# Two-layer forward pass with gated mixers, routed experts, attention and feed-forward

A Trainium2 kernel in raw Bass, and a series of changes to it. Each change is traced through the code, then its result is given.

The kernel keeps a 256-token activation in `xT` and runs eleven stages over it, among them `mixer_ab`, `moe`, `mixer_rglru`, `ffn` and `mixer2`. PE does the matmuls into eight PSUM banks, ACT and DVE evacuate and transform them, and SP streams weights through two rings of six slots. Ordering is explicit: each `Engine` counts on its own semaphore the finished instructions that went through `done`, `done` returns a `Ticket`, and `wait` turns tickets into `wait_ge` thresholds that include the rates of the open loops. `make` builds the program twice, so that the second build knows the loop rates and marks found by the first. In `moe` the experts are served 32 tokens at a time, and further passes run under `nc.If` when the largest token count exceeds what has been served.

## The inputs

The reference program's inputs, by name, type and shape:

~~~text
x: float32 [1, 256, 1024]
norm_mix_g: float32 [2, 1024]
norm_ffn_g: float32 [2, 1024]
norm_final_g: float32 [1024]
ab_w_in: float32 [1, 1024, 2560]
a_ln_g: float32 [1, 512]
a_ws: float32 [1, 4, 128, 128]
a_ws_b: float32 [1, 4, 128]
b_conv_w: float32 [1, 3, 512]
ab_w_out: float32 [1, 1024, 1024]
c_w_in: float32 [1, 1024, 2048]
c_conv_w: float32 [1, 4, 1024]
c_conv_b: float32 [1, 1024]
c_w_a: float32 [1, 8, 128, 128]
c_b_a: float32 [1, 1024]
c_w_x: float32 [1, 8, 128, 128]
c_b_x: float32 [1, 1024]
c_lambda: float32 [1, 1024]
c_w_out: float32 [1, 1024, 1024]
moe_w_rg: float32 [2, 1024, 4]
moe_b_rg: float32 [2, 4]
moe_w_re: float32 [2, 1024, 32]
moe_b_re: float32 [2, 32]
moe_w_gate: float32 [2, 32, 1024, 512]
moe_w_up: float32 [2, 32, 1024, 512]
moe_w_down: float32 [2, 32, 512, 1024]
ln_ffn1_2: float32 [2, 1024]
w_ffn1_gu_2: float32 [2, 1024, 5632]
w_ffn1_down_2: float32 [2, 2816, 1024]
ln_mix_2: float32 [2, 1024]
w_in_2: float32 [2, 1024, 3328]
pool_w_2: float32 [2, 4, 128, 128]
pool_scale_2: float32 [2, 512]
w_pool_branch_2: float32 [2, 512, 1024]
q_norm_2: float32 [2, 64]
k_norm_2: float32 [2, 64]
sinks_2: float32 [2, 8]
w_attn_branch_2: float32 [2, 512, 1024]
w_out_2: float32 [2, 1024, 1024]
ln_ffn2_2: float32 [2, 1024]
w_ffn2_gu_2: float32 [2, 1024, 5632]
w_ffn2_down_2: float32 [2, 2816, 1024]
~~~

## The kernel

This version passes the check below. Parts that the changes do not touch are left out, as marked.

~~~python
from contextlib import ExitStack, contextmanager
import numpy as np
import concourse.bass as bass
from concourse import mybir
from concourse.alu_op_type import AluOpType as ALU
F32 = mybir.dt.float32
I32 = mybir.dt.int32
BF16 = mybir.dt.bfloat16
ACTF = mybir.ActivationFunctionType
X = mybir.AxisListType.X
P = 128
D = 1024
KD = D // P
T = 256
TT = T // P
EPS = 1e-6
D_A = 512
NA = D_A // P
N_GROUPS, PER_GROUP = 4, 8
N_EXP = N_GROUPS * PER_GROUP
D_EXP = 512
FE = D_EXP // P
CAP = 32
QUAD = P // CAP
QUADS = N_EXP // QUAD
D_FF = 2816
GF = 2
N_GRP = D_FF // P // GF
HD = 64
N_Q, N_KV = 8, 2
N_HEADS = N_Q + N_KV
WINDOWS = (2, 4, 8, 16)
EDGE = max(WINDOWS)
ROT = HD // 4
NEG = -1e30
RING = 6
CHUNK = 256
RING_F = KD * CHUNK
EXP_F = KD * D_EXP
WORK_F = 8320
def constant_table():
# ... lines 42 to 45 left out
    parts.append(("iota", np.tile(np.arange(CAP, dtype=np.float64), (P, 1))))
    parts.append(("rank_g", np.tile(N_GROUPS - np.arange(N_GROUPS), (P, 1))))
    parts.append(("rank_e", np.tile(N_EXP - np.arange(N_EXP), (P, 1))))
# ... lines 49 to 55 left out
    parts.append(("rcount", np.tile(cnt.reshape(1, -1), (P, 1))))
# ... lines 57 to 64 left out
def small_layout():
    cols = [("norm_mix_g", 2 * KD), ("norm_ffn_g", 2 * KD), ("norm_final_g", KD),
            ("b_conv_w", 3 * NA), ("c_conv_w", 4 * KD), ("c_conv_b", KD), ("c_b_a", KD),
            ("c_b_x", KD), ("c_lambda", KD), ("ln_ffn1_2", 2 * KD), ("ln_mix_2", 2 * KD),
            ("ln_ffn2_2", 2 * KD), ("pool_scale_2", 2 * 4),
            ("a_ln_g", D_A), ("a_ws_b", NA * P), ("moe_b", 2 * (N_GROUPS + N_EXP)),
            ("q_norm_2", 2 * HD), ("k_norm_2", 2 * HD), ("sinks_2", 2 * N_Q)]
    where, at = {}, 0
    for name, n in cols:
        where[name] = (at, n)
        at += n
    return where, at
class Counter:
    def __init__(self, name, sem, step):
        self.name, self.sem, self.step, self.const = name, sem, step, 0
class Ticket:
    def __init__(self, counter, const, loops):
        self.counter, self.const, self.loops = counter, const, loops
class Loop:
    def __init__(self, prog, name, n):
        self.prog, self.name, self.n, self.open = prog, name, n, True
        self.entry = {}
    def rate(self, counter):
        return self.prog.rates.get((self.name, counter.name), 0)
    def mark(self, name, ticket):
        self.prog.new_marks[(self.name, name)] = ticket.const - self.entry.get(ticket.counter.name, 0)
        assert ticket.loops[-1] is self
    def last_time(self, name, counter):
        off = self.prog.marks.get((self.name, name), 0)
        c = self.entry.get(counter.name, 0) + off - self.rate(counter)
        return Ticket(counter, c, tuple(self.prog.loops))
class Program:
    def __init__(self, nc, rates, marks):
        self.nc, self.rates, self.marks = nc, rates, marks
        self.new_rates, self.new_marks = {}, {}
        self.loops, self.counters, self.engines = [], [], []
        self.turns = nc.alloc_semaphore("turns")
    def counter(self, name, step=1):
        c = Counter(name, self.nc.alloc_semaphore(name), step)
        self.counters.append(c)
        return c
    def now(self, counter):
        return Ticket(counter, counter.const, tuple(self.loops))
    @contextmanager
    def loop(self, name, n):
        lp = Loop(self, name, n)
        lp.entry = {c.name: c.const for c in self.counters}
        with self.nc.Fori(0, n) as i:
            lp.i = i
            self.loops.append(lp)
            yield lp
            self.loops.pop()
            for e in self.engines:
                e.seen = {k: v for k, v in e.seen.items() if lp not in k[1]}
        lp.open = False
        for c in self.counters:
            per = c.const - lp.entry.get(c.name, 0)
            self.new_rates[(name, c.name)] = per
            c.const += (n - 1) * per
class Engine:
    def __init__(self, prog, e, name):
        self.prog, self.e, self.name, self.seen = prog, e, name, {}
        self.count = prog.counter(name)
        prog.engines.append(self)
    def wait(self, *tickets):
        for t in tickets:
            if t is None:
                continue
            if isinstance(t, (list, tuple)):
                self.wait(*t)
                continue
            const, live = t.const, []
            for lp in t.loops:
                if lp.open:
                    live.append(lp)
                else:
                    const += (lp.n - 1) * lp.rate(t.counter)
            if const <= 0 and not live:
                continue
            key = (t.counter, tuple(live))
            if self.seen.get(key, -1) >= const:
                continue
            self.seen[key] = const
            value = const
            for lp in live:
                if lp.rate(t.counter):
                    value = value + lp.i * lp.rate(t.counter)
            self.e.wait_ge(t.counter.sem, value)
    def done(self, instruction):
        instruction.then_inc(self.count.sem, 1)
        self.count.const += 1
        return self.prog.now(self.count)
    def then(self, instruction):
        t = self.done(instruction)
        self.wait(t)
        return t
    def last(self):
        return self.prog.now(self.count)
    def step(self):
        self.e.sem_inc(self.prog.turns, 1)
class Buffer:
    def __init__(self, ap=None):
        self.ap, self.ready, self.free = ap, None, None
def build(nc, a, out, rates=None, marks=None, upto=None):
    pr = Program(nc, rates or {}, marks or {})
    PE, ACT, DVE, POOL, SP = (Engine(pr, e, n) for e, n in (
# ... lines 171 to 174 left out
    def sb(name, cols, dt=F32):
        return nc.alloc_sbuf_tensor(name, [P, cols], dt)
# ... lines 177 to 180 left out
    def C(name):
        return consts[:, cw[name][0]:cw[name][0] + cw[name][1]]
    def S(name, at=0, n=None):
        c0, width = sw[name]
        return small[:, c0 + at:c0 + at + (width - at if n is None else n)]
# ... lines 186 to 194 left out
    ps = nc.alloc_psum_tensor("ps", [P, 8, 512], F32)
    bank = [Buffer(ps[:, b, :]) for b in range(8)]
    x_state, h_state, work_state = Buffer(xT), Buffer(hT), Buffer()
    once = {}
    def load(name, dst, src, eng=SP):
        c = once.get(name) or pr.counter("ld_" + name, 16)
        once[name] = c
        eng.e.dma_start(dst, src).then_inc(c.sem, 16)
        c.const += 16
        return pr.now(c)
# ... lines 205 to 210 left out
    def dense_load(s, pieces):
        for dst, src in pieces(dense_ring[s]):
            nc.sync.dma_start(dst, src).then_inc(slot_count[s].sem, 16)
            slot_count[s].const += 16
    def queue_stage(chunks):
        for j, c in enumerate(chunks):
            slot_queue[j % RING].append(c)
    def dense_release(s, ticket):
        if slot_queue[s]:
            SP.wait(ticket)
            dense_load(s, slot_queue[s].pop(0))
    def dense_ready(engine, s):
        engine.wait(pr.now(slot_count[s]))
    def cols(w, c0, n=CHUNK, k=KD):
        def pieces(buf):
            return [(buf[:, 0:k * n].rearrange("p (k n) -> p k n", k=k),
                     w[:, c0:c0 + n].rearrange("(k p) n -> p k n", p=P))]
        return pieces
    def rows(w, r):
        def pieces(buf):
            src = w[bass.ds(r * GF * P, GF * P), :]
            return [(buf[:, 0:GF * D].rearrange("p (f n) -> p f n", f=GF),
                     src.rearrange("(f p) n -> p f n", p=P))]
        return pieces
    def cols_at(w, g, base):
        def pieces(buf):
            src = w[:, bass.ds(g * CHUNK + base, CHUNK)]
            return [(buf[:, :].rearrange("p (k n) -> p k n", k=KD),
                     src.rearrange("(k p) n -> p k n", p=P))]
        return pieces
    exp_count = [pr.counter(f"expert{s}_loaded", 16) for s in range(RING)]
    def expert_piece(layer, pair, s):
        e, m = pair * 2 + s % 2, s // 2
        w = a[("moe_w_gate", "moe_w_up", "moe_w_down")[m]]
        src = w[bass.ds(e + layer * N_EXP, 1), :, :].rearrange("o (k p) n -> p (o k) n", p=P)
        return expert_ring[s].rearrange("p (k n) -> p k n", k=KD if m < 2 else FE), src
    def expert_load(layer, pair, s, counts=None):
        c = (counts or exp_count)[s]
        nc.sync.dma_start(*expert_piece(layer, pair, s)).then_inc(c.sem, 16)
        c.const += 16
    ffn_w = [(a["w_ffn1_gu_2"], a["w_ffn1_down_2"]), (a["w_ffn2_gu_2"], a["w_ffn2_down_2"])]
    def ffn_chunks(layer, which):
        gu, dn = (w[layer] for w in ffn_w[which])
        first = []
        for g in range(2):
            first += [cols_at(gu, g, 0), cols_at(gu, g, D_FF), rows(dn, g)]
        return first
# ... lines 258 to 262 left out
        def pool_w(buf):
            return [(buf[:, 0:4 * P].rearrange("p (g d) -> p g d", g=4),
                     a["pool_w_2"][layer].rearrange("g c d -> c g d"))]
        def attn_rows(c0):
            def pieces(buf):
                v = buf[:, :].rearrange("p (j n) -> p j n", j=4)
                return [(v[g * HD:(g + 1) * HD, :, :],
                         wa[g * 4 * HD:(g + 1) * 4 * HD, c0:c0 + 512].rearrange("(j c) n -> c j n", c=HD))
                        for g in range(2)]
            return pieces
# ... lines 273 to 280 left out
    def lru_w(w):
        return lambda buf: [(buf[:, 0:KD * P].rearrange("p (h d) -> p h d", h=KD),
                             w.rearrange("h c d -> c h d"))]
# ... lines 284 to 301 left out
    PE.wait(z_ready)
    def copy_out(engine, dst, src):
        return engine.done(nc.scalar.copy(dst, src) if engine is ACT else nc.vector.tensor_copy(dst, src))
    def transpose_block(src_of, dst, n, bank0, width=P, engines=(ACT, DVE)):
        tickets = []
        for b in range((n + 3) // 4):
# ... lines 308 to 314 left out
            e.wait(t)
            buf.free = copy_out(e, dst[:, 4 * b * P:(4 * b + m) * P], buf.ap[:, 0:m * P])
            tickets.append(buf.free)
        return tickets
    def flat(ap):
        return ap.rearrange("p k t -> p (k t)")
    def rms_norm(gain):
# ... lines 322 to 324 left out
        for q in range(4):
            t = ACT.done(nc.scalar.activation(hT[:, 2 * q:2 * q + 2, :], xT[:, 2 * q:2 * q + 2, :], ACTF.Square))
            PE.wait(t)
            for k in (2 * q, 2 * q + 1):
# ... lines 329 to 332 left out
        ACT.wait(t)
        t = ACT.done(nc.scalar.activation(rinv[:, :], rinv[:, :], ACTF.Sqrt))
        DVE.wait(t)
        DVE.then(nc.vector.reciprocal(rinv[:, :], rinv[:, :]))
# ... lines 337 to 340 left out
    def project(n_chunks, rhs, nk, evacuate, bank_of, tiles=2, rhs_ready=None):
        for j in range(n_chunks):
# ... lines 343 to 356 left out
            evacuate(j, bufs, t)
    def add_to_x(scale=None):
        def evacuate(j, bufs, t):
            DVE.wait(t)
            xs = flat(xT)[:, j * 2 * T:(j + 1) * 2 * T]
            if scale is None:
                ins = nc.vector.tensor_tensor(xs, bufs[0].ap, xs, ALU.add)
            else:
                ins = nc.vector.scalar_tensor_tensor(xs, bufs[0].ap, scale, xs, ALU.mult, ALU.add)
            bufs[0].free = x_state.ready = DVE.done(ins)
        return evacuate
# ... lines 368 to 384 left out
    def mixer_ab():
        def tile(at, n, w=T):
            return work[:, at:at + n * w].rearrange("p (k t) -> p k t", k=n)
        yT = tile(0, KD)
        v_tok = tile(2048, TT, D_A)
        PAD = 2
# ... lines 391 to 400 left out
        PE.wait(t)
        ws_done = transpose_block(lambda h: ws_rows[:, h, :], flat(wsT), NA, 7, engines=(ACT,))
        v_done = []
        for j in range(2):
# ... lines 405 to 416 left out
            buf.free = ACT.done(nc.scalar.activation(
                v_tok[:, :, j * CHUNK:(j + 1) * CHUNK], buf.ap.rearrange("p (a n) -> p a n", a=TT),
                ACTF.Gelu_apprx_tanh))
            v_done.append(buf.free)
        def layer_norm():
            DVE.wait(v_done)
            cen = tile(0, TT, D_A)
            for tt in range(TT):
# ... lines 425 to 431 left out
                ACT.wait(t)
                t = ACT.done(nc.scalar.activation(s[:, 2:3], s[:, 1:2], ACTF.Sqrt))
                DVE.wait(t)
                DVE.then(nc.vector.reciprocal(s[:, 3:4], s[:, 2:3]))
# ... lines 436 to 439 left out
        def evacuate(j, bufs, t):
# ... lines 441 to 464 left out
            else:
                ACT.wait(t, state["ln"])
                bufs[0].free = ACT.done(nc.scalar.activation(yT[:, part, :], src2, ACTF.Gelu_apprx_tanh))
                state["u"] = bufs[0].free
        def seq(n):
            return [3 + n % 4]
# ... lines 471 to 492 left out
        for h in range(NA):
            m = bank[h // 2].ap[:, (h % 2) * T:(h % 2 + 1) * T].rearrange("p (c t) -> p c t", c=TT)
            bias = S("a_ws_b", h * P, P).unsqueeze(1).to_broadcast([P, TT, P])
            tmp = acc[:, h, :].rearrange("p (c t) -> p c t", c=TT)
            DVE.then(nc.vector.tensor_tensor(tmp, m, bias, ALU.add))
            y_ready.append(DVE.done(nc.vector.tensor_tensor(yT[:, h, :], acc[:, h, :], yT[:, h, :], ALU.mult)))
        bank[0].free = bank[1].free = y_ready[-1]
        y_ready += [state["yb"]] * NA
        project(4, lambda k: yT[:, k, :], KD, add_to_x(), lambda j: [2 + j % 4], rhs_ready=y_ready)
        work_state.free = [PE.last(), DVE.last(), ACT.last()]
    def mixer_rglru():
        def tile(at, n=KD, w=T):
            return work[:, at:at + n * w].rearrange("p (k t) -> p k t", k=n)
        PAD = 3
# ... lines 507 to 510 left out
        ra = tile(2048 + KD * (T + PAD) + KD * T)
        cst = work[:, 8256:8256 + 6 * KD].rearrange("p (n k) -> p n k", k=KD)
        for e in compute:
            e.wait(work_state.free)
        DVE.then(nc.vector.memset(pad[:, :, 0:PAD], 0.0))
        lam = S("c_lambda")
        y, s, s2, pol = (cst[:, n, :] for n in range(1, 5))
        DVE.then(nc.vector.tensor_scalar(s, lam, -1.0, None, ALU.mult))
        t = DVE.then(nc.vector.tensor_tensor(s, s, lam, ALU.min))
        ACT.wait(t)
        t = ACT.done(nc.scalar.activation(y, s, ACTF.Exp))
        DVE.wait(t)
        DVE.then(nc.vector.tensor_scalar(s, y, 2.0, None, ALU.add))
# ... lines 524 to 533 left out
        DVE.then(nc.vector.scalar_tensor_tensor(pol, pol, -2.0, s, ALU.mult, ALU.add))
        DVE.then(nc.vector.tensor_scalar(cst[:, 0, :], pol, 8.0, None, ALU.mult))
        DVE.then(nc.vector.tensor_scalar(cst[:, 4, :], S("c_b_a"), 0.5, None, ALU.mult))
        half_b = DVE.then(nc.vector.tensor_scalar(cst[:, 5, :], S("c_b_x"), 0.5, None, ALU.mult))
        xr_ready = {}
        def evacuate(j, bufs, t):
            part, src = slice(2 * (j % 4), 2 * (j % 4) + 2), bufs[0].ap.rearrange("p (f t) -> p f t", f=2)
            ACT.wait(t)
            if j >= 4:
                bufs[0].free = ACT.done(nc.scalar.activation(gate[:, part, :], src, ACTF.Gelu_apprx_tanh))
                return
            bufs[0].free = ACT.done(nc.scalar.copy(pad[:, part, PAD:], src))
            DVE.wait(bufs[0].free)
            for c in (2 * j, 2 * j + 1):
                DVE.then(nc.vector.tensor_scalar(xr[:, c, :], pad[:, c, 0:T], S("c_conv_w", c, 1),
                                                 S("c_conv_b", c, 1), ALU.mult, ALU.add))
                for tap in (1, 2, 3):
                    xr_ready[c] = DVE.then(nc.vector.scalar_tensor_tensor(
                        xr[:, c, :], pad[:, c, tap:tap + T], S("c_conv_w", tap * KD + c, 1),
                        xr[:, c, :], ALU.mult, ALU.add))
        project(8, lambda k: hT[:, k, :], KD, evacuate, lambda j: [1 + j % 6], rhs_ready=h_state.ready)
        h_state.free = PE.last()
        gate_ready = ACT.last()
        ACT.wait(half_b, DVE.last())
        for m in range(2):
            dense_ready(PE, m)
            w = dense_ring[m][:, 0:KD * P].rearrange("p (h d) -> p h d", h=KD)
            for h in range(KD):
                buf = bank[h]
                PE.wait(xr_ready[h], buf.free)
                ins = mm(buf.ap[:, 0:T], w[:, h, :], xr[:, h, :], start=True, stop=True)
                t = PE.done(ins)
                ACT.wait(t)
                dst = (ra, bx)[m]
                buf.free = tt_ = ACT.done(nc.scalar.activation(
                    dst[:, h, :], buf.ap[:, 0:T], ACTF.Tanh, bias=cst[:, 4 + m, h:h + 1], scale=0.5))
            dense_release(m, t)
        DVE.wait(tt_)
        DVE.then(nc.vector.tensor_scalar(flat(ra), flat(ra), 0.5, 0.5, ALU.mult, ALU.add))
        for h in range(KD):
            t = DVE.done(nc.vector.tensor_scalar(ra[:, h, :], ra[:, h, :], cst[:, 0, h:h + 1], None, ALU.mult))
        DVE.wait(t)
        ACT.wait(t, h_state.free)
        hf = flat(hT)
        t1 = ACT.done(nc.scalar.activation(hf, flat(ra), ACTF.Tanh, scale=-1.0))
        t2 = ACT.done(nc.scalar.activation(flat(ra), flat(ra), ACTF.Exp))
        DVE.then(nc.vector.tensor_scalar(flat(bx), flat(bx), 0.5, 0.5, ALU.mult, ALU.add))
        DVE.then(nc.vector.tensor_tensor(flat(bx), flat(bx), flat(xr), ALU.mult))
        DVE.wait(t1, t2)
        DVE.then(nc.vector.tensor_tensor(flat(xr), flat(ra), flat(ra), ALU.mult))
        DVE.then(nc.vector.scalar_tensor_tensor(flat(xr), flat(xr), 1.0, hf, ALU.add, ALU.mult))
        t = DVE.last()
        ACT.wait(t)
        t = ACT.done(nc.scalar.activation(flat(xr), flat(xr), ACTF.Sqrt))
        DVE.wait(t, gate_ready)
        DVE.then(nc.vector.tensor_tensor(flat(bx), flat(bx), flat(xr), ALU.mult))
        y_ready = []
        for h in range(KD):
            DVE.then(nc.vector.tensor_tensor_scan(xr[:, h, :], ra[:, h, :], bx[:, h, :], 0.0, ALU.mult, ALU.add))
            y_ready.append(DVE.done(nc.vector.tensor_tensor(gate[:, h, :], gate[:, h, :], xr[:, h, :], ALU.mult)))
        for j in range(4):
            s = 2 + j
            dense_ready(PE, s)
            w = dense_ring[s][:, :].rearrange("p (k n) -> p k n", k=KD)
            buf = bank[j]
            PE.wait(buf.free)
            for f in range(2):
                for k in range(KD):
                    PE.wait(y_ready[k])
                    ins = mm(buf.ap[:, f * T:(f + 1) * T], w[:, k, f * P:(f + 1) * P], gate[:, k, :],
                             start=k == 0, stop=k == KD - 1)
            t = PE.done(ins)
            dense_release(s, t)
            add_to_x()(j, [buf], t)
        work_state.free = [PE.last(), DVE.last(), ACT.last()]
        h_state.free = [PE.last(), DVE.last()]
    def moe(layer):
        NG, NE = N_GROUPS, N_EXP
        at = [0]
        def wk(n):
            at[0] += n
            assert at[0] <= WORK_F
            return work[:, at[0] - n:at[0]]
        h_tok = wk(TT * D)
        xs = wk(KD * P).rearrange("p (k c) -> p k c", k=KD)
        y_slots = wk(D)
        silu_g = [wk(2 * P) for _ in range(2)]
        hid = [wk(2 * P) for _ in range(2)]
        hidT = [wk(2 * P) for _ in range(2)]
        pick = wk(TT * P)
        pick_g = wk(TT * P)
        spread = wk(T)
        w_route = wk(KD * (NG + NE))
        lg = wk(TT * (NG + NE)).rearrange("p (a n) -> p a n", a=TT)
        posm, gates, chosen, tmp_e, one1 = (wk(TT * NE).rearrange("p (a n) -> p a n", a=TT) for _ in range(5))
        gmx = wk(TT * 8).rearrange("p (a n) -> p a n", a=TT)
        goh = wk(TT * NG).rearrange("p (a n) -> p a n", a=TT)
        flag = most_tokens[:, layer:layer + 1]
        for e in compute:
            e.wait(work_state.free)
        SP.wait(work_state.free)
        wr = w_route.rearrange("p (k n) -> p k n", k=KD)
        load("route", wr[:, :, 0:NG], a["moe_w_rg"][layer].rearrange("(k p) n -> p k n", p=P))
        w_loaded = load("route", wr[:, :, NG:], a["moe_w_re"][layer].rearrange("(k p) n -> p k n", p=P))
        rms_norm(S("norm_ffn_g", layer * KD, KD))
        PE.wait(h_state.ready)
        h_done = transpose_block(lambda i: hT[:, i % KD, (i // KD) * P:(i // KD + 1) * P], h_tok, TT * KD, 1)
        PE.wait(w_loaded, bank[6].free)
        n = NG + NE
        for tt in range(TT):
            for k in range(KD):
                ins = mm(bank[6].ap[:, tt * n:(tt + 1) * n], hT[:, k, tt * P:(tt + 1) * P], wr[:, k, :],
                         start=k == 0, stop=k == KD - 1)
        t = PE.done(ins)
        h_state.free = t
        DVE.wait(t)
        V = nc.vector
        bias = S("moe_b", layer * n, n).unsqueeze(1).to_broadcast([P, TT, n])
        bank[6].free = DVE.then(V.tensor_tensor(lg, bank[6].ap[:, 0:TT * n].rearrange("p (a n) -> p a n", a=TT), bias, ALU.add))
        def bc(ap, m):
            return ap.to_broadcast([P, TT, m])
        def first_max(dst, values, rank, m, mx, mi):
            DVE.then(V.tensor_reduce(mx, values, X, ALU.max))
            DVE.then(V.tensor_tensor(dst, values, bc(mx, m), ALU.is_equal))
            DVE.then(V.tensor_tensor(dst, dst, rank.unsqueeze(1).to_broadcast([P, TT, m]), ALU.mult))
            DVE.then(V.tensor_reduce(mi, dst, X, ALU.max))
            DVE.then(V.tensor_tensor(dst, dst, bc(mi, m), ALU.is_equal))
        g = lg[:, :, 0:NG]
        col = [gmx[:, :, i:i + 1] for i in range(8)]
        first_max(goh, g, C("rank_g"), NG, col[0], col[1])
        t = DVE.then(V.tensor_tensor(g, g, bc(col[0], NG), ALU.subtract))
        ACT.wait(t)
        t = ACT.done(nc.scalar.activation(g, g, ACTF.Exp))
        DVE.wait(t)
        DVE.then(V.tensor_reduce(col[2], g, X, ALU.add))
# ... lines 669 to 682 left out
        ACT.wait(t)
        t = ACT.done(nc.scalar.activation(col[4], col[4], ACTF.Exp))
        DVE.wait(t)
        DVE.then(V.tensor_scalar(col[5], col[4], 1.0, None, ALU.add))
# ... lines 687 to 695 left out
        mm(B7[:, 0:NE], C("before"), chosen[:, 0, :], start=True, stop=True)
        mm(B7[:, NE:2 * NE], C("ones"), chosen[:, 0, :], start=True, stop=False)
        mm(B7[:, NE:2 * NE], C("before"), chosen[:, 1, :], start=False, stop=True)
        mm(B7[:, 2 * NE:3 * NE], C("ones"), chosen[:, 0, :], start=True, stop=False)
        t = PE.done(mm(B7[:, 2 * NE:3 * NE], C("ones"), chosen[:, 1, :], start=False, stop=True))
        DVE.wait(t)
        r2 = B7[:, 0:TT * NE].rearrange("p (a n) -> p a n", a=TT)
        DVE.then(V.scalar_tensor_tensor(posm, r2, 1.0, chosen, ALU.add, ALU.mult))
        DVE.then(V.tensor_scalar(posm, posm, -1.0, None, ALU.add))
        DVE.then(V.tensor_reduce(col[6][:, 0], B7[:, 2 * NE:3 * NE], X, ALU.max))
        flag_ready = DVE.then(V.tensor_copy(flag[:, 0:1], col[6][:, 0]))
        bank[7].free = flag_ready
        DVE.wait(h_done)
# ... lines 709 to 718 left out
        def quad_body(quad, counts, release, before):
# ... lines 720 to 751 left out
            for pair in range(2):
# ... lines 753 to 771 left out
                ACT.wait(t, before(f"silu{pair}", DVE))
                silu_ready = ACT.done(nc.scalar.activation(silu_g[pair], b.ap[:, 0:half], ACTF.Silu))
                DVE.wait(silu_ready, before(f"hid{pair}", PE))
                t = DVE.done(V.tensor_tensor(hid[pair], silu_g[pair], b.ap[:, half:], ALU.mult))
# ... lines 776 to 806 left out
                    ins = mm(b.ap[:, j * T:(j + 1) * T], y_slots[:, (2 * q + j) * P:(2 * q + j + 1) * P], spread,
                             start=True, stop=True)
                t = PE.done(ins)
                DVE.wait(t, before("x_dve", DVE) if q == 0 else None)
                xsl = flat(xT)[:, q * 2 * T:(q + 1) * 2 * T]
                ends[f"bank{bn}"] = ends["x_dve"] = DVE.done(V.tensor_tensor(xsl, b.ap, xsl, ALU.add))
            ends["y"] = ends["spread"] = t
        def close(lp):
            for name, t in ends.items():
                lp.mark(name, t)
        DVE.wait(x_state.ready)
        with pr.loop(f"quads{layer}", QUADS - 1) as lp:
            def load_next(pair, s, t):
                SP.wait(t)
                expert_load(layer, pair + 1, s)
            quad_body(lp.i, exp_count, load_next, lambda name, e: lp.last_time(name, e.count))
            close(lp)
        closed = dict(ends)
        def load_last(pair, s, t):
            if pair == 2 * QUADS - 2:
                load_next(pair, s, t)
        quad_body(QUADS - 1, exp_count, load_last, lambda name, e: closed[name])
        def more(tag, above, passes):
            for e in pr.engines:
                e.wait(flag_ready, PE.last(), ACT.last(), DVE.last())
            most = nc.values_load(flag[0:1, 0:1], min_val=0, max_val=T)
            keep = [(e, e.count, dict(e.seen)) for e in pr.engines]
            with nc.If(most > above):
                for e in pr.engines:
                    e.count = pr.counter(f"{e.name}_{tag}{layer}")
                counts = [pr.counter(f"expert{s}_{tag}{layer}", 16) for s in range(RING)]
                def one_pass():
                    DVE.then(V.tensor_scalar(posm, posm, -float(CAP), None, ALU.add))
                    DVE.step()
                    with pr.loop(f"quads_{tag}{layer}", QUADS) as lq:
                        for s in range(RING):
                            expert_load(layer, lq.i * 2, s, counts)
                        def load_second(pair, s, t):
                            if len(seconds) < RING:
                                seconds.append(s)
                                SP.wait(t)
                                expert_load(layer, pair + 1, s, counts)
                        seconds = []
                        quad_body(lq.i, counts, load_second, lambda name, e: None)
                        turn = [PE.last(), ACT.last(), DVE.last()]
                        for e in (PE, ACT, DVE, SP):
                            e.wait(turn)
                            e.step()
                if passes == 1:
                    one_pass()
                else:
                    with pr.loop(f"passes_{tag}{layer}", passes):
                        one_pass()
            for e, c, seen in keep:
                e.count, e.seen = c, seen
        more("more", CAP, 1)
        more("rest", 2 * CAP, T // CAP - 2)
        x_state.ready = DVE.last()
        if layer == 0:
            for s in range(RING):
                expert_load(1, 0, s)
        for b in bank:
            b.free = DVE.last()
        for e in compute:
            e.wait(DVE.last(), ACT.last(), PE.last())
        work_state.free = [PE.last(), DVE.last(), ACT.last()]
    hid_f = [work[:, i * 512:(i + 1) * 512] for i in range(2)]
    silu_f = [work[:, (2 + i) * 512:(3 + i) * 512] for i in range(2)]
    def ffn(layer, which, gain):
        tag = f"ffn{layer}{which}"
        gu, dn = (w[layer] for w in ffn_w[which])
        rms_norm(gain)
        for e in compute:
            e.wait(work_state.free)
        acc = [bank[4 + q] for q in range(4)]
        for b in acc:
            PE.wait(b.free)
            mm(b.ap, zeros[:, 0:P], zeros[:, :], start=True, stop=False, skip_group_check=True)
        now = {}
        def gate_up(par, before, release):
            for m in range(2):
# ... lines 888 to 898 left out
                if m == 0:
                    ACT.wait(t, before(f"bank{par}", DVE))
                    gt = ACT.done(nc.scalar.activation(silu_f[par], b.ap, ACTF.Silu))
            DVE.wait(t, gt, before(f"hid{par}", PE))
            now[f"bank{par}"] = now[f"ready{par}"] = DVE.done(
                nc.vector.tensor_tensor(hid_f[par], silu_f[par], bank[2 * par + 1].ap, ALU.mult))
        def down(par, ready, release):
            s = 3 * par + 2
            dense_ready(PE, s)
            PE.wait(ready)
            w = dense_ring[s][:, 0:GF * D].rearrange("p (f n) -> p f n", f=GF)
            for k in range(KD):
                for f in range(GF):
                    ins = mm(acc[k // 2].ap[:, (k % 2) * T:(k % 2 + 1) * T], w[:, f, k * P:(k + 1) * P],
                             hid_f[par][:, f * T:(f + 1) * T], start=False, stop=False, skip_group_check=True)
            t = PE.done(ins)
            now[f"hid{par}"] = t
            release(s, t)
        for b in range(4):
            PE.wait(bank[b].free)
        none = lambda name, e: None
        def first_release(s, t):
            SP.wait(t)
            dense_load(s, cols_at(gu, 2, 0 if s % 3 == 0 else D_FF))
        gate_up(0, none, first_release)
        loop_turns = (N_GRP - 1) // 2 - 1
        with pr.loop(tag, loop_turns) as lp:
            before = lambda name, e: lp.last_time(name, e.count)
            def release(ahead):
                def go(s, t):
                    SP.wait(t)
                    m = s % 3
                    g = lp.i * 2 + ahead
                    dense_load(s, rows(dn, g) if m == 2 else cols_at(gu, g, 0 if m == 0 else D_FF))
                return go
# ... lines 934 to 939 left out
        closed = dict(now)
        after = lambda name, e: closed[name]
        gate_up(1, after, dense_release)
        down(0, closed["ready0"], dense_release)
# ... lines 944 to 956 left out
    def mixer2(layer):
        V = nc.vector
# ... lines 959 to 962 left out
        def wk(n):
            at[0] += n
            return expert_mem[:, at[0] - n:at[0]]
        U = N_HEADS
# ... lines 967 to 988 left out
        for j in range(3):
# ... lines 990 to 1001 left out
            for tt in range(TT):
                src = buf.ap[:, tt * CHUNK:(tt + 1) * CHUNK]
                if j < 2:
                    dst = qk[:, tt, 0:N_Q, :].rearrange("p (i g) c -> p i g c", g=2)[:, :, j, :]
                    buf.free = ACT.done(nc.scalar.copy(dst, src.rearrange("p (i c) -> p i c", i=4)))
                else:
                    ACT.done(nc.scalar.copy(qk[:, tt, N_Q:U, :].rearrange("p u c -> p (u c)"), src[:, 0:P]))
                    buf.free = ACT.done(nc.scalar.copy(v_tok[:, tt, :], src[:, P:2 * P]))
        v_ready = ACT.last()
        def head_norm_rope():
# ... lines 1012 to 1018 left out
            ACT.wait(t)
            t = ACT.done(nc.scalar.activation(mf, mf, ACTF.Sqrt))
            DVE.wait(t)
            DVE.then(V.reciprocal(mf, mf))
# ... lines 1023 to 1066 left out
        def softmax():
            DVE.wait(got["scores"])
            nm, mx, sk, sm = stat[:, 0:8], stat[:, 8:16], stat[:, 16:24], stat[:, 24:32]
            for blk in (1, 0):
# ... lines 1071 to 1087 left out
                for h in range(N_Q):
                    ACT.done(nc.scalar.activation(pb[:, h, :], pb[:, h, :], ACTF.Exp, bias=nm[:, h:h + 1],
                                                  accum_out=sm[:, h:h + 1]))
                t = ACT.done(nc.scalar.activation(sk, sk, ACTF.Exp))
                DVE.wait(t)
                DVE.then(V.tensor_tensor(sm, sm, sk, ALU.add))
                DVE.then(V.reciprocal(sm, sm))
                got["prob", blk] = DVE.then(V.tensor_tensor(pb, pb, sm.unsqueeze(2).to_broadcast([P, N_Q, w]), ALU.mult))
        def pooling():
            L = T + 16
            src, dst = uT, s2
            for n, w in enumerate(WINDOWS):
                sh = w // 2
                DVE.then(V.tensor_tensor(dst[:, n:, 16:L], src[:, n:, 16:L], src[:, n:, 16 - sh:L - sh], ALU.add))
                DVE.done(V.tensor_scalar(poolT[:, n, EDGE:], dst[:, n, 16 + EDGE:L], 1.0 / w, None, ALU.mult))
                DVE.then(V.tensor_tensor(poolT[:, n, 0:EDGE], dst[:, n, 16:16 + EDGE],
                                         C("rcount")[:, n * EDGE:(n + 1) * EDGE], ALU.mult))
                t = DVE.then(V.tensor_tensor(poolT[:, n, :], poolT[:, n, :], uT[:, n, 16:L], ALU.subtract))
                src, dst = dst, (s4 if dst is s2 else s2)
            return t
        for buf in (uT, s2, s4):
# ... lines 1109 to 1111 left out
        for j in range(3, 13):
# ... lines 1113 to 1127 left out
            else:
                c = 2 * (j - 5)
                buf.free = ACT.done(nc.scalar.activation(sig[:, c:c + 2, :], src, ACTF.Tanh, scale=0.5))
                if j == 6:
                    got["sig"] = None
# ... lines 1133 to 1157 left out
        srcs = [(0, h, 0) for h in range(N_Q)] + [(1, h, kb) for h in range(N_Q) for kb in range(2)]
        p_done = transpose_block(lambda i: prob[srcs[i][0]][:, srcs[i][1], srcs[i][2] * P:(srcs[i][2] + 1) * P],
                                 pT, 3 * N_Q, 0)
        PE.wait(p_done)
        DVE.wait(DVE.last())
        def pT_of(blk, h, kb):
            i = h if blk == 0 else N_Q + 2 * h + kb
            return pT[:, i * P:(i + 1) * P]
        PE.wait(bank[6].free, bank[7].free)
        for j in range(4):
            for g in range(2):
                h = g * 4 + j
                o = bank[6 + j // 2].ap[g * HD:(g + 1) * HD, (j % 2) * T:(j % 2 + 1) * T]
                mm(o[:, 0:P], v_tok[:, 0, g * HD:(g + 1) * HD], pT_of(0, h, 0), start=True, stop=True)
                mm(o[:, P:2 * P], v_tok[:, 0, g * HD:(g + 1) * HD], pT_of(1, h, 0), start=True, stop=False)
                ins = mm(o[:, P:2 * P], v_tok[:, 1, g * HD:(g + 1) * HD], pT_of(1, h, 1), start=False, stop=True)
        t = PE.done(ins)
        ACT.wait(t)
# ... lines 1176 to 1180 left out
        for br in range(2):
            rhs = (poolY, oT)[br]
            PE.wait((pool_ready, o_ready)[br])
            for c in range(2):
# ... lines 1185 to 1187 left out
                for q in range(2):
# ... lines 1189 to 1197 left out
                    src = buf.ap.rearrange("p (f t) -> p f t", f=2)
                    dst = merged[:, k0:k0 + 2, :] if br == 0 else sig[:, 8 + k0:8 + k0 + 2, :]
                    buf.free = DVE.then(V.scalar_tensor_tensor(dst, sig[:, br * 8 + k0:br * 8 + k0 + 2, :], 1.0,
                                                               src, ALU.add, ALU.mult))
                    if br == 1:
                        got["m", k0] = DVE.done(V.tensor_tensor(merged[:, k0:k0 + 2, :], merged[:, k0:k0 + 2, :], dst, ALU.add))
                dense_release(s, t)
        project(4, lambda k: merged[:, k, :], KD, add_to_x(0.5), lambda j: [j],
                rhs_ready=[got["m", k // 2 * 2] for k in range(KD)])
        work_state.free = [PE.last(), DVE.last(), ACT.last()]
    def finish(final_norm=True):
# ... lines 1209 to 1218 left out
        for tt in range(TT):
            done = transpose_block(lambda i, tt=tt: src[:, i, tt * P:(tt + 1) * P],
                                   o_tok[:, tt * D:(tt + 1) * D], KD, 1 + 2 * tt)
            SP.wait(done)
# ... lines 1223 to 1226 left out
    def stages():
        yield "ab", lambda: (rms_norm(S("norm_mix_g", 0, KD)), mixer_ab())
        yield "moe0", lambda: moe(0)
        yield "rglru", lambda: (rms_norm(S("norm_mix_g", KD, KD)), mixer_rglru())
        yield "moe1", lambda: moe(1)
        yield "final", final_of_block1
        for layer in range(2):
            yield f"ffn1_{layer}", lambda layer=layer: ffn(layer, 0, S("ln_ffn1_2", layer * KD, KD))
            yield f"mix_{layer}", lambda layer=layer: mixer2(layer)
            yield f"ffn2_{layer}", lambda layer=layer: ffn(layer, 1, S("ln_ffn2_2", layer * KD, KD))
    def final_of_block1():
        rms_norm(S("norm_final_g"))
        DVE.wait(h_state.ready)
        for q in range(2):
            DVE.then(nc.vector.tensor_copy(xT[:, 4 * q:4 * q + 4, :], hT[:, 4 * q:4 * q + 4, :]))
        x_state.ready = DVE.last()
    for name, stage in stages():
        stage()
        if name == upto:
            break
    finish(final_norm=False)
    return pr.new_rates, pr.new_marks
WEIGHTS = ["a_ws", "ab_w_in", "ab_w_out", "c_w_in", "c_w_a", "c_w_x", "c_w_out", "moe_w_rg", "moe_w_re",
           "moe_w_gate", "moe_w_up", "moe_w_down", "w_ffn1_gu_2", "w_ffn1_down_2", "w_in_2", "pool_w_2",
           "w_pool_branch_2", "w_attn_branch_2", "w_out_2", "w_ffn2_gu_2", "w_ffn2_down_2"]
def lay_out(inputs):
    f = lambda n: np.asarray(inputs[n])
    col = lambda v: np.moveaxis(v.reshape(*v.shape[:-1], v.shape[-1] // P, P), -1, 0).reshape(P, -1)
    row = lambda v: np.broadcast_to(v.reshape(1, -1), (P, v.size))
    parts = [col(f(n)) for n in ("norm_mix_g", "norm_ffn_g", "norm_final_g", "b_conv_w", "c_conv_w", "c_conv_b",
                                 "c_b_a", "c_b_x", "c_lambda", "ln_ffn1_2", "ln_mix_2", "ln_ffn2_2", "pool_scale_2")]
    moe_b = np.concatenate([f("moe_b_rg"), f("moe_b_re")], axis=1)
    parts += [row(v) for v in (f("a_ln_g"), f("a_ws_b"), moe_b, f("q_norm_2"), f("k_norm_2"), f("sinks_2"))]
    small = np.ascontiguousarray(np.concatenate(parts, axis=1))
    arrays = {"x": f("x").reshape(T, D), "consts": constant_table()[1], "small": small}
    for n in WEIGHTS:
        v = f(n)
        if n.startswith(("a_", "ab_", "c_")):
            v = v[0]
        elif n.startswith(("moe_w_gate", "moe_w_up", "moe_w_down")):
            v = v.reshape(2 * N_EXP, *v.shape[2:])
        arrays[n] = v
    return {n: np.ascontiguousarray(v) for n, v in arrays.items()}
def make(arrays, upto=None):
    import concourse.bacc as bacc
    counts = ({}, {})
    for _ in range(2):
        nc = bacc.Bacc("TRN2", target_bir_lowering=False, num_devices=1)
        aps = {n: nc.dram_tensor("in_" + n, v.shape, mybir.dt.from_np(v.dtype), kind="ExternalInput").ap()
               for n, v in arrays.items()}
        out = nc.dram_tensor("out", (T, D), F32, kind="ExternalOutput").ap()
        counts = build(nc, aps, out, *counts, upto=upto)
    return nc
def kernel(**inputs):
    from concourse.bass_utils import run_bass_kernel_spmd
    arrays = lay_out(inputs)
    nc = make(arrays)
    r = run_bass_kernel_spmd(nc, [{"in_" + n: v for n, v in arrays.items()}], core_ids=[0])
    return r.results[0]["out"].reshape(1, T, D)
~~~

## The check

Each version is built for the chip and then run in the instruction-level simulator with its race detector on. The run must end, and the outputs must be finite and agree with the reference within bounds. A version can fail by a data race (a PSUM bank conflict among them), a semaphore race, a deadlock, NaN or inf, wrong values, a read of memory that it has not written, or a refusal by the build. The simulator fills memory that was never written with NaN and refuses most reads of bytes that still belong to an earlier tile.

## Change 1, to the kernel above

~~~diff
--- before.py
+++ after.py
@@ -837,7 +837,6 @@
                 counts = [pr.counter(f"expert{s}_{tag}{layer}", 16) for s in range(RING)]
                 def one_pass():
                     DVE.then(V.tensor_scalar(posm, posm, -float(CAP), None, ALU.add))
-                    DVE.step()
                     with pr.loop(f"quads_{tag}{layer}", QUADS) as lq:
                         for s in range(RING):
                             expert_load(layer, lq.i * 2, s, counts)
~~~

The change removes the `DVE.step()` between the subtraction of `CAP` from `posm` and the inner quads loop of `one_pass`. Two things are to be checked: whether the wait that `DVE.then` issues after writing `posm` still holds back the loop's first read of `posm`, and whether no wait in the program relies on that increment of `turns`.

`DVE.then(V.tensor_scalar(posm, posm, -float(CAP), None, ALU.add))` calls `done`, which attaches `then_inc(self.count.sem, 1)`, and then `self.wait(t)`. Inside the `If` DVE has a new counter, so in `more("more", CAP, 1)` the threshold is 1. In the `rest` call, with T // CAP - 2 = 6 passes, it is 1 plus `lp.i` times the pass's rate, which is that pass's own increment. This `wait_ge` lies on DVE's stream behind the subtraction and ahead of the inner loop of 8 trips. DVE's reads of `posm` in the loop come after it, and other engines still rely on DVE tickets that have not changed. The deleted line followed the wait and did not issue it.

`step` is `self.e.sem_inc(self.prog.turns, 1)`. `turns` comes straight from `nc.alloc_semaphore("turns")`, not from `Program.counter`. `Engine.wait` waits on `t.counter.sem`, and a ticket names a `Counter`, which `turns` lacks. Rates and marks are differences of `Counter.const`, which `step` leaves alone, so every threshold stays as it was and reachable.

Verdict: it passes the check.

Result: the version passed the check.

## Change 2, to the kernel above

~~~diff
--- before.py
+++ after.py
@@ -565,8 +565,10 @@
                 t = PE.done(ins)
                 ACT.wait(t)
                 dst = (ra, bx)[m]
-                buf.free = tt_ = ACT.done(nc.scalar.activation(
-                    dst[:, h, :], buf.ap[:, 0:T], ACTF.Tanh, bias=cst[:, 4 + m, h:h + 1], scale=0.5))
+                tt_ = ACT.done(nc.scalar.activation(dst[:, h, :], buf.ap[:, (h % 2) * T:(h % 2 + 1) * T],
+                                                    ACTF.Tanh, bias=cst[:, 4 + m, h:h + 1], scale=0.5))
+                if h % 2:
+                    buf.free = tt_
             dense_release(m, t)
         DVE.wait(tt_)
         DVE.then(nc.vector.tensor_scalar(flat(ra), flat(ra), 0.5, 0.5, ALU.mult, ALU.add))
~~~

The change makes the `Tanh` activation in `mixer_rglru` read columns of `bank[h]` selected by `h % 2`, and updates `buf.free` only for odd `h`. Two things are to be checked: whether the columns each activation reads are those that the `mm` for that `h` wrote, and whether each bank's `free` covers its latest activation before a later matmul writes that bank.

For each `h` the matmul writes `buf.ap[:, 0:T]`, columns 0 to 255 of `bank[h]`. The activation now reads columns 256 to 511 when `h` is odd. Those hold data from before the `m` loop, so four of eight heads get wrong gates. That is one fault, but it shows only when the outputs are compared after the run.

The other fault is met during the run. At `m = 0`, `h = 0`, ACT's `Tanh` reads bank 0, and `if h % 2:` skips the update, so `bank[0].free` keeps a ticket taken before the `m` loop. PE goes on through the other heads, waiting on `xr_ready[h]`, DVE tickets, and on bank tickets that also predate the loop.

At `m = 1`, `h = 0`, `PE.wait(xr_ready[h], buf.free)` names neither that `Tanh` nor a later one, and `dense_ready(PE, m)` names a weight load. PE may then write bank 0 while ACT still reads it. The Trainium skill's PSUM page makes two engines on one bank and quadrant a collision that the hardware does not arbitrate, so this is a race.

Verdict: it fails with a data race.

Result: the version failed with a data race.

~~~text
PsumBankConflict: PSUM bank conflict (core 0): PE WRITE(ps) and the earlier Activation READ(ps) both use PSUM bank 0, partitions 0-31, and nothing orders them: the earlier instruction is Activation instruction #80 and engine PE is only synchronized with Activation instructions through #79. Two engines may not access one 2048-byte PSUM bank within the same 32-partition quadrant at the same time, reads included and whether or not their bytes overlap (here partitions 0-127 on Activation and 0-127 on PE): the bank is one single-ported RAM per partition and the hardware does not arbitrate. On trn2 the NEFF runs to completion and NRT reports TRAINIUM_NC_ERROR_TYPE_PSUM_COLLISION (NRT_EXEC_COMPLETED_WITH_ERR, code 1004), a colliding read can return corrupted data and a colliding Activation or DVE write is mostly dropped; measured for every pairing of a PE write, an Activation read or write and a DVE read or write in one block, clean across quadrants and across banks. Order the two with a semaphore wait, or put them on different banks. (neuron-cc's scheduler fences such pairs, in a pass concourse does not run; Tile serializes the accesses to each PSUM bank.)
[cut]
~~~

## Change 3, to the kernel above

~~~diff
--- before.py
+++ after.py
@@ -851,7 +851,6 @@
                         turn = [PE.last(), ACT.last(), DVE.last()]
                         for e in (PE, ACT, DVE, SP):
                             e.wait(turn)
-                            e.step()
                 if passes == 1:
                     one_pass()
                 else:
~~~

The change removes `e.step()` after `e.wait(turn)` at the end of the inner quads loop in `one_pass`, for PE, ACT, DVE and SP. Two things are to be checked: whether no wait in the program relies on those increments of `turns`, and whether each engine's wait on `turn` still takes effect before its next iteration reuses the expert slots, scratch tiles and banks.

`step` raises `turns`, which `Program.__init__` allocates directly. The waits go through `self.e.wait_ge(t.counter.sem, value)`, and a ticket's counter is one made by `Program.counter`; `turns` has none. The 4 × 8 = 32 increments that disappear from each pass therefore feed no ticket. `lp.entry` and the rates range over `self.counters` of `Program`, so no threshold moves either.

`turn = [PE.last(), ACT.last(), DVE.last()]` is taken at the end of the body, and `e.wait(turn)` stays for PE, ACT, DVE and SP. Each value is the ticket's `const` plus `lp.i` times the rate of every open loop, so a trip waits for everything those three engines counted in it. `Engine.wait` omits one of these only where that engine has already waited for the same or a higher value.

The waits precede the back branch on each of the four queues. SP meets them before the next trip's six `expert_load` calls, and the Trainium skill's DMA page places such waits on the issuing sequencer, before dispatch. PE, ACT and DVE meet them before reusing banks, `silu_g` and `hid`, for which `before` returns `None` here.

Verdict: it passes the check.

Result: the version passed the check.
